# A change to a kernel

A Trainium2 kernel in raw Bass. Each change is traced through the code before it is run; then its result is given, and at the end why.

## The inputs

From the reference program:

~~~python
D_MODEL = 1024
BATCH = 1
SEQ = 256
DEPTH = 2
DEC_BATCH = 8
DEC_SEQ = 4
PAST_LEN = 1024
PAGE_SIZE = 128
N_EVEN = (DEPTH + 1) // 2
N_ODD = DEPTH // 2
H_A = 8
D_A = 64
Q_BLOCK = 128
MIX_A = H_A * D_A
H_B = 4
DK_B = 128
DV_B = 128
CONV_W = 4
DELTA_CHUNK = 64
CONV_DIM = H_B * (2 * DK_B + DV_B)
MIX_B = H_B * DV_B
MIX_EVEN = MIX_A + MIX_B
EVEN_WIDTHS = (MIX_A, MIX_A, MIX_A, H_A, CONV_DIM, H_B, H_B, MIX_B)
EVEN_PROJ = MIX_A * 3 + H_A + CONV_DIM + 2 * H_B + MIX_B
D_C = 2 * D_MODEL
H_C = 8
GD_C = D_C // H_C
CHUNK_C = 128
N_GROUPS = 4
EXPERTS_PER_GROUP = 8
N_EXPERTS = N_GROUPS * EXPERTS_PER_GROUP
TOP_K_INNER = 2
D_EXPERT = 256
EPS = 1e-6
kernel_name = 'fox_deltanet_gmlp_hmoe_step'
~~~

The reference program's inputs, by name, type and shape:

~~~text
x_prompt: float32 [1, 256, 1024]
x_sample: float32 [8, 4, 1024]
cache_k: float32 [1, 80, 128, 8, 64]
cache_v: float32 [1, 80, 128, 8, 64]
cache_logf: float32 [1, 80, 128, 8]
state_delta: float32 [1, 8, 4, 128, 128]
state_conv: float32 [1, 8, 3, 1536]
page_table: int32 [8, 8]
norm_mix: float32 [2, 1024]
norm_ffn: float32 [2, 1024]
norm_final: float32 [1024]
w_in_even: float32 [1, 1024, 3600]
w_out_even: float32 [1, 1024, 1024]
fox_forget_bias: float32 [1, 8]
dn_conv_w: float32 [1, 4, 1536]
dn_a_log: float32 [1, 4]
dn_dt_bias: float32 [1, 4]
dn_norm_w: float32 [1, 128]
w_in_odd: float32 [1, 1024, 4096]
gm_ln_w: float32 [1, 2048]
gm_ln_b: float32 [1, 2048]
gm_spatial_w: float32 [1, 8, 128, 128]
gm_spatial_b: float32 [1, 8, 128]
w_out_odd: float32 [1, 2048, 1024]
moe_router_group: float32 [2, 1024, 4]
moe_router_expert: float32 [2, 1024, 32]
moe_w_gate: float32 [2, 32, 1024, 256]
moe_w_up: float32 [2, 32, 1024, 256]
moe_w_down: float32 [2, 32, 256, 1024]
~~~

## The kernel

This version passes the check below. Parts that the changes do not touch are left out, as marked.

~~~python
from contextlib import ExitStack
import concourse.bass as bass
from concourse import mybir
F32 = mybir.dt.float32
I32 = mybir.dt.int32
ALU = mybir.AluOpType
ACT = mybir.ActivationFunctionType
AX = mybir.AxisListType
P = 128
D = 1024
KD = D // P
TP, NB, QS = 256, 8, 4
TS = NB * QS
T = TP + TS
TOK = [(0, 128), (128, 128), (256, TS)]
EPS = 1e-6
HA, DA = 8, 64
NPAIR = HA // 2
NPAGE, PG = 8, 128
HB, DB = 4, 128
CW = 4
NCT = 12
XC = (CW - 1) + TP + NB * (CW - 1 + QS)
XS = CW - 1 + TP
BIG = 1.0e30
NG, EG = 4, 8
NE = NG * EG
DE = 256
FT = DE // P
C = 96
ROUNDS = T // C
ITERS = ROUNDS * NG
SLOTS = 8
UNIT = 2048
EVEN_UNITS, ODD_UNITS, MOE_UNITS = 18, 24, 3 * EG
DC = 2048
NU = DC // P
HC = 8
SEMS = """x_loaded small_loaded pagetab_loaded consts ss_done rms_done h_ready hT_ps hT_done
# ... lines 40 to 53 left out
def build(nc, t):
    ctx = ExitStack()
    with ctx:
        def sb(name, shape, dt=F32):
            return ctx.enter_context(nc.sbuf_tensor(name, shape, dt))
        s = Named({n: ctx.enter_context(nc.semaphore(n)) for n in SEMS})
        s_w = [ctx.enter_context(nc.semaphore(f"w_slot{i}")) for i in range(SLOTS)]
        s_k = [ctx.enter_context(nc.semaphore(f"k_slot{i}")) for i in range(4)]
        s_v = [ctx.enter_context(nc.semaphore(f"v_slot{i}")) for i in range(4)]
        ps = ctx.enter_context(nc.psum_tensor("ps", [P, 8, 512], F32))
        x = sb("x", [P, 3, D])
        htok = sb("htok", [P, 3, D])
# ... lines 66 to 69 left out
        ident = sb("ident", [P, P])
# ... lines 71 to 89 left out
        def col(i, n=1):
            return sm[:, i:i + n]
        ss, rms, rr, epsb = col(0, 15), col(15, 15), col(30, 15), col(45)
# ... lines 93 to 107 left out
        lsum, lmu, lss, lrs = col(443, 24), col(467, 3), col(470, 3), col(473, 3)
        epsq = col(476)
        fz1 = col(477, 24)
        def wk(off, *dims):
            n = 1
            for d in dims:
                n *= d
            a = work[:, off:off + n]
            if len(dims) == 2:
                return a.rearrange("p (a b) -> p a b", a=dims[0])
            if len(dims) == 3:
                return a.rearrange("p (a b c) -> p a b c", a=dims[0], b=dims[1])
            return a
# ... lines 121 to 124 left out
        A = 10692
# ... lines 126 to 160 left out
        vrow = wk(0, 3, DC)
# ... lines 162 to 166 left out
        sqj = wk(18496, DC)
# ... lines 168 to 171 left out
        M = 18496
        hg = wk(M, KD, C)
        pm = wk(M + 768, 3, C)
# ... lines 175 to 188 left out
        g8 = rt[:, :, 204:212]
        def bc(ap, shape):
            return ap.to_broadcast(shape)
        w_in = t["w_in_even"][0].rearrange("(p k) c -> p k c", k=KD)
# ... lines 193 to 195 left out
        WG, WU, WD = t["moe_w_gate"], t["moe_w_up"], t["moe_w_down"]
        COLS = [1544 + c * 256 for c in range(6)] + [3088, 3344] + [c * 256 for c in range(6)]
# ... lines 198 to 200 left out
        def kview(u):
            return ring[:, u % SLOTS, :].rearrange("p (k c) -> p k c", k=KD)
        def cview(u):
            return ring[:, u % SLOTS, :].rearrange("p (c d) -> p c d", c=2)
        MOE0 = [EVEN_UNITS, EVEN_UNITS + ITERS * MOE_UNITS + ODD_UNITS]
        ODD0 = EVEN_UNITS + ITERS * MOE_UNITS
        def wait_unit(eng, u, it=0):
            eng.wait_ge(s_w[u % SLOTS], 16 * (u // SLOTS + 1) + it * (16 * MOE_UNITS // SLOTS))
        def more(eng, layer):
            eng.wait_ge(s.flag_ready, layer + 1)
            return eng.value_load(flag[0:1, layer:layer + 1], min_val=0, max_val=1)
        def skip_rounds(eng, layer, *counts):
            for sm_, per in counts:
                eng.wait_ge(sm_, (layer * ITERS + NG) * per)
                eng.sem_inc(sm_, (ITERS - NG) * per)
        block = ctx.enter_context(nc.Block())
        @block.sync
        def _(sp):
# ... lines 219 to 221 left out
            def load(u, src, it=0):
                sp.dma_start(ring[:, u % SLOTS, :].rearrange("p (a b) -> p a b", a=src.shape[1]) if len(src.shape) == 3
                             else ring[:, u % SLOTS, :], src).then_inc(s_w[u % SLOTS], 16)
            def even_used(u):
                if u < 14:
                    sp.wait_ge(s.proj_ps, 2 * (u + 1))
                else:
                    sp.wait_ge(s.w_used, u - 13)
            def odd_used(j):
                if j < 8:
                    sp.wait_ge(s.gm_v_ps, 3 * (j + 1))
                elif j < 16:
                    sp.wait_ge(s.gm_u_ps, 2 * (j - 7))
                else:
                    sp.wait_ge(s.w_used, 4 + j - 15)
            def moe_used(layer, it, j):
                n = (it + layer * ITERS) * EG + j // 3 + 1
                sp.wait_ge((s.g_used, s.gu_ps, s.dn_used)[j % 3], n)
            def moe_load(layer, group, it, j):
                e = group * EG + j // 3
                w = (WG, WU, WD)[j % 3][layer, bass.ds(e, 1)]
                load(MOE0[layer] + j, w.rearrange("e (p k) f -> p (e k f)", p=P))
# ... lines 244 to 268 left out
                def first_groups(r):
                    with sp.Fori(0, NG - 1) as g:
                        it = g + r * NG
                        for j in range(SLOTS, MOE_UNITS + SLOTS):
                            moe_used(layer, it, j - SLOTS)
                            if j < MOE_UNITS:
                                moe_load(layer, g, it, j)
                            else:
                                moe_load(layer, g + 1, it + 1, j - MOE_UNITS)
                def last_group(r, last):
                    it = r * NG + NG - 1
                    for j in range(SLOTS, MOE_UNITS + (0 if last else SLOTS)):
                        moe_used(layer, it, j - SLOTS)
                        if j < MOE_UNITS:
                            moe_load(layer, NG - 1, it, j)
                        else:
                            moe_load(layer, 0, it + 1, j - MOE_UNITS)
# ... lines 286 to 304 left out
            sp.wait_ge(s.fin_y, 3)
            sp.dma_start(t["y_prompt"][0, 0:P, :], htok[:, 0, :]).then_inc(s.out_misc, 16)
            sp.dma_start(t["y_prompt"][0, P:TP, :], htok[:, 1, :]).then_inc(s.out_misc, 16)
            sp.dma_start(t["y_sample"].rearrange("b q d -> (b q) d"), htok[0:TS, 2, :]).then_inc(s.out_misc, 16)
            sp.wait_ge(s.out_misc, 16 * 17)
        @block.gpsimd
        def _(pool):
            n = [0]
            def ch(ins):
                n[0] += 1
                ins.then_inc(s.pool_chain, 1)
                pool.wait_ge(s.pool_chain, n[0])
            def sel(ap, pattern, base, cm, fill=0.0, op=ALU.is_ge):
                ch(nc.gpsimd.affine_select(out=ap, in_=ap, compare_op=op, fill=fill, base=base,
                                           pattern=pattern, channel_multiplier=cm))
# ... lines 320 to 362 left out
        def _(pe):
            mm = nc.tensor.matmul
            tr = nc.tensor.transpose
            def transpose_h(n):
                pe.wait_ge(s.h_ready, 3 * (n + 1))
                for k in range(KD):
                    if k >= 4:
                        pe.wait_ge(s.hT_done, KD * n + k - 3)
                    for i, (r0, m) in enumerate(TOK):
                        last = tr(ps[:, k % 4, r0:r0 + m], htok[0:m, i, k::KD], ident[0:m, 0:m])
                    last.then_inc(s.hT_ps, 1)
                pe.wait_ge(s.hT_done, KD * (n + 1))
            def out_proj(u0, units, first_used):
                for j in range(units):
                    wait_unit(pe, u0 + j)
                    w = cview(u0 + j)
                    for c in range(2):
                        lhs = mixT if units == 4 else uT
                        for i, (r0, m) in enumerate(TOK):
                            for hf in range(2):
                                last = mm(ps[0:m, 2 * i + hf, :], lhs[:, 2 * j + c, r0:r0 + m],
                                          w[:, c, 512 * hf:512 * (hf + 1)],
                                          start=(j == 0 and c == 0), stop=(j == units - 1 and c == 1))
                    last.then_inc(s.w_used, 1)
# ... lines 387 to 393 left out
            last.then_inc(s.fz_ps, 1)
            tr(ps[:, 6, 0:48], cwr[0:48, :], ident[0:48, 0:48]).then_inc(s.cw_ps, 1)
            for c in range(NCT):
                last = tr(ps[:, 5, 24 * c:24 * (c + 1)], scin[0:24, P * c:P * (c + 1)], ident[0:24, 0:24])
# ... lines 398 to 425 left out
            def pa_scores(h):
# ... lines 427 to 431 left out
                for qb, c0, nk in ((0, 0, P), (1, P, TP)):
# ... lines 433 to 436 left out
                    if qb:
                        mm(b[:, c0 + P:c0 + nk], bc(nlf[:, 1, h:h + 1], [P, P]), ut,
                           start=False, stop=False, skip_group_check=True)
                    last = mm(b[:, c0 + nk - P:c0 + nk], ident[:, :], negq[:, :], start=False, stop=True,
                              skip_group_check=True)
                last.then_inc(s.pa_s_ps, 1)
            def pa_out(h):
# ... lines 444 to 449 left out
                for j in range(3):
                    last = tr(ps[:, 2 + h % 2, P * j:P * (j + 1)], pP[:, h % 2, P * j:P * (j + 1)], ident[:, :])
                last.then_inc(s.pa_pt_ps, 1)
                pe.wait_ge(s.pa_pt, h + 1)
# ... lines 454 to 467 left out
            def k_transpose(n):
                pe.wait_ge(s_k[n % 4], 16 * (n // 4 + 1))
                if n >= 2:
                    pe.wait_ge(s.kt_done, n - 1)
                for c in range(NPAIR):
                    last = tr(ps[:, 3 + n % 2, P * c:P * (c + 1)], kring[:, n % 4, P * c:P * (c + 1)], ident[:, :])
                last.then_inc(s.kt_ps, 1)
            for grp in range(2):
# ... lines 476 to 499 left out
                for b in range(4 * grp, 4 * grp + 4):
                    for c in range(NPAIR):
                        last = mm(ps[:, 2, 0:TS], qz[:, NPAIR * b + c, :], qkT[:, 4 + c, TP:T],
                                  start=False, stop=(b % 4 == 3 and c == 3), skip_group_check=True)
                last.then_inc(s.sa_s_ps, 1)
                pe.wait_ge(s.sa_p, grp + 1)
                if grp:
                    pe.wait_ge(s.sa_o, 2)
                for j in range(9):
                    m = P if j < 8 else TS
                    if j == 8:
                        last = tr(ps[0:TS, 7, 0:P], sS[:, 1024:1056], ident[:, :])
                    else:
                        last = tr(ps[:, 5 + j // 4, P * (j % 4):P * (j % 4 + 1)], sS[:, P * j:P * (j + 1)], ident[:, :])
                last.then_inc(s.sa_pt_ps, 1)
                pe.wait_ge(s.sa_pt, grp + 1)
                ov = ps[:, 7, 128:256].rearrange("p (b c j) -> p b c j", b=4, c=NPAIR)
                for n in range(32):
# ... lines 518 to 520 left out
                    for c in range(NPAIR):
                        last = mm(ov[:, bl, c, :], vring[:, g % 4, P * c:P * (c + 1)],
                                  sPT[:, pg, 32 * bl + 8 * c:32 * bl + 8 * c + 8], start=(n == 0 and c == 0), stop=False,
                                  skip_group_check=True)
                    last.then_inc(s.vpage_free, 1)
                for bl in range(4):
                    for c in range(NPAIR):
                        last = mm(ov[:, bl, c, :], vtok[0:TS, 2, P * c:P * (c + 1)],
                                  sPT[0:TS, 8, 32 * bl + 8 * c:32 * bl + 8 * c + 8], start=False,
                                  stop=(bl == 3 and c == 3), skip_group_check=True)
                last.then_inc(s.sa_o_ps, 1)
            pe.wait_ge(s.dl_sq, 1)
# ... lines 533 to 539 left out
            for j in range(6):
# ... lines 541 to 543 left out
                for c in range(4):
                    last = tr(ps[0:m, j % 3, P * c:P * (c + 1)], cv[:, (4 if j % 2 == 0 else 8) + c, r0:r0 + m],
                              ident[:, :])
                last.then_inc(s.dl_tok_ps, 1)
            for i in range(3):
                m = TOK[i][1]
                tri = ut if i < 2 else utS
                for h in range(HB):
                    last = mm(ps[:, 3 + i, P * h:P * h + m], bc(gg[0:m, i, h:h + 1], [m, P]), tri,
                              start=True, stop=True)
                last.then_inc(s.dl_R_ps, 1)
# ... lines 555 to 560 left out
            pe.wait_ge(s.dl_tok, 6)
            for i, (r0, m) in enumerate(TOK):
                if i:
                    pe.wait_ge(s.dl_kk, 2 * i)
# ... lines 565 to 591 left out
            pe.wait_ge(s.dl_t, 1 + 2 * nu)
            for i, (r0, m) in enumerate(TOK):
                if i:
                    pe.wait_ge(s.dl_w, 2 * i)
# ... lines 596 to 620 left out
            for h in range(HB):
                last = tr(ps[0:TS, 5, P * h:P * (h + 1)], vsT[:, TS * h:TS * (h + 1)], ident[:, :])
            last.then_inc(s.dl_vt_ps, 1)
            pe.wait_ge(s.dl_vs, 1)
            for h in range(HB):
                b = ps[:, 6 + h % 2, :]
                if h >= 2:
                    pe.wait_ge(s.dl_o, h - 1)
                for i, (r0, m) in enumerate(TOK):
                    mm(b[:, r0:r0 + m], wv[0:m, i, h, :], dQK[0:m, i, h, 0:m], start=(i == 0), stop=False,
                       skip_group_check=True)
                mm(b[:, P:TP], Sp[:, 0, h, :], cv[:, h, P:TP], start=False, stop=False, skip_group_check=True)
                for q in range(NB):
                    last = mm(b[:, TP + QS * q:TP + QS * (q + 1)], S0[:, HB * q + h, :],
                              cv[:, h, TP + QS * q:TP + QS * (q + 1)], start=False, stop=q == NB - 1,
                              skip_group_check=True)
                last.then_inc(s.dl_o_ps, 1)
            pe.wait_ge(s.dl_vexp, NB)
            vx = vexp.rearrange("p b (h e) -> p b h e", h=HB)
            for j in range(8):
                h, q = j // 2, j % 2
                if j >= 2:
                    pe.wait_ge(s.dl_su, j - 1)
                mm(ps[:, j % 2, :], kdt[0:TS, 2, h, :], vx[0:TS, 4 * q:4 * q + 4, h, :], start=True,
                   stop=True).then_inc(s.dl_su_ps, 1)
            pe.wait_ge(s.dl_osq, 1)
            pe.wait_ge(s.dl_st_out, 1)
            for h in range(HB):
                mm(ps[:, 2 + h, 0:T], one, osq[:, h, :], start=True, stop=True).then_inc(s.dl_oss_ps, 1)
            pe.wait_ge(s.dl_mixed, HB)
            pe.wait_ge(s.dl_su, 8)
            pe.wait_ge(s.dl_o, HB)
            out_proj(14, 4, 0)
            def moe(layer, n):
                transpose_h(n)
                for i, (r0, m) in enumerate(TOK):
                    for k in range(KD):
                        last = mm(ps[0:m, 4, 36 * i:36 * i + 36], hT[:, k, r0:r0 + m], wr[:, layer, k, :],
                                  start=k == 0, stop=k == KD - 1)
                last.then_inc(s.rl_ps, 1)
                pe.wait_ge(s.rt_oh, layer + 1)
                for i, (r0, m) in enumerate(TOK):
                    for j in range(i + 1):
                        n_ = TOK[j][1]
                        last = mm(ps[0:m, 5, 4 * i:4 * i + 4], (ut if j == i else one)[0:n_, 0:m], oh4[0:n_, j, :],
                                  start=j == 0, stop=j == i)
                for j in range(3):
                    n_ = TOK[j][1]
                    last = mm(ps[0:1, 5, 16:20], one[0:n_, 0:1], oh4[0:n_, j, :], start=j == 0, stop=j == 2)
                last.then_inc(s.rank_ps, 1)
                pe.wait_ge(s.rank_done, layer + 1)
                def iteration(li):
                    it = li + layer * ITERS
                    pe.wait_ge(s.perm_ready, 3 * it + 3)
                    for k in range(KD):
                        for i, (r0, m) in enumerate(TOK):
                            last = mm(ps[:, k // 4, C * (k % 4):C * (k % 4 + 1)], htok[0:m, i, k::KD], pm[0:m, i, :],
                                      start=i == 0, stop=i == 2)
                    last.then_inc(s.hg_ps, 1)
                    for e in range(EG):
                        for i, (r0, m) in enumerate(TOK):
                            last = mm(ps[:, 6 + e // 4, C * (e % 4):C * (e % 4 + 1)], bc(g8[0:m, i, e:e + 1], [m, P]),
                                      pm[0:m, i, :], start=i == 0, stop=i == 2)
                    last.then_inc(s.gs_ps, 1)
                    for i, (r0, m) in enumerate(TOK):
                        last = tr(ps[0:C, 4, r0:r0 + m], pm[0:m, i, :], ident[0:m, 0:m])
                    last.then_inc(s.pt_ps, 1)
                    pe.wait_ge(s.hg_done, 2 * it + 2)
                    def down(e):
                        u = MOE0[layer] + 3 * e + 2
                        wait_unit(pe, u, li)
                        pe.wait_ge(s.act_done, it * EG + e + 1)
                        if e == 0:
                            pe.wait_ge(s.pt_done, it + 1)
                        w = cview(u)
                        for f in range(FT):
                            for hf in range(2):
                                last = mm(ps[0:C, 4 + hf, :], av[:, e % 2, f, :], w[:, f, 512 * hf:512 * (hf + 1)],
                                          start=(e == 0 and f == 0), stop=(e == EG - 1 and f == FT - 1))
                        last.then_inc(s.dn_used, 1)
                    for e in range(EG):
                        if e >= 2:
                            pe.wait_ge(s.act_done, it * EG + e - 1)
                        b = ps[:, 2 + e % 2, 0:4 * C].rearrange("p (a f c) -> p a f c", a=2, f=FT)
                        for a in range(2):
                            u = MOE0[layer] + 3 * e + a
                            wait_unit(pe, u, li)
                            w = kview(u)
                            for f in range(FT):
                                for k in range(KD):
                                    last = mm(b[:, a, f, :], w[:, k, f::FT], hg[:, k, :], start=k == 0,
                                              stop=k == KD - 1)
                            last.then_inc((s.g_used, s.gu_ps)[a], 1)
                        if e:
                            down(e - 1)
                    down(EG - 1)
                    pe.wait_ge(s.ysb_done, 2 * it + 2)
                    pe.wait_ge(s.gs_done, 2 * it + 2)
                    for j in range(6):
                        i, (r0, m) = j // 2, TOK[j // 2]
                        if j >= 4:
                            pe.wait_ge(s.xadd, it * 6 + j - 3)
                        mm(ps[0:m, (0, 1, 6, 7)[j % 4], :], pmT[0:C, r0:r0 + m], ysb[0:C, 512 * (j % 2):512 * (j % 2 + 1)],
                           start=True, stop=True).then_inc(s.sc_ps, 1)
                with pe.Fori(0, NG) as li:
                    iteration(li)
                with pe.If(more(pe, layer) > 0):
                    with pe.Fori(NG, ITERS) as li:
                        iteration(li)
                with pe.Else():
                    skip_rounds(pe, layer, (s.hg_ps, 1), (s.gs_ps, 1), (s.pt_ps, 1), (s.g_used, EG), (s.gu_ps, EG),
# ... lines 732 to 735 left out
            for j in range(8):
                wait_unit(pe, ODD0 + j)
                w = kview(ODD0 + j)
                for i, (r0, m) in enumerate(TOK):
                    if j >= 2:
                        pe.wait_ge(s.gm_v, 3 * (j - 2) + i + 1)
# ... lines 742 to 746 left out
            for h in range(HC):
                if h == 4:
                    pe.wait_ge(s.ws_done, 4)
                last = tr(ps[:, 6, P * (h % 4):P * (h % 4 + 1)], wsn[:, h, :], ident[:, :])
                last.then_inc(s.ws_ps, 1)
            pe.wait_ge(s.ws_done, 9)
# ... lines 753 to 769 left out
            for c in range(NU):
# ... lines 771 to 774 left out
                mm(b[:, 0:T], cum[0:1, 512:640], bsr[0:1, h, :], start=True, stop=False, skip_group_check=True)
                for i, (r0, m) in enumerate(TOK):
                    last = mm(b[:, r0:r0 + m], vrow[0:m, i, P * c:P * (c + 1)],
                              wmT[:, h, :] if i < 2 else wS[0:TS, h, :], start=False, stop=i == 2,
                              skip_group_check=True)
# ... lines 780 to 784 left out
        def _(act):
            n = [0]
            A_ = nc.scalar.activation
            def ch(ins):
                n[0] += 1
                ins.then_inc(s.act_chain, 1)
                act.wait_ge(s.act_chain, n[0])
# ... lines 792 to 810 left out
            def norm_stats(n_):
                for i, (r0, m) in enumerate(TOK):
                    A_(htok[0:m, i, :], x[0:m, i, :], ACT.Square,
                       accum_out=ss[0:m, 3 * n_ + i:3 * n_ + i + 1]).then_inc(s.ss_done, 1)
                act.wait_ge(s.ss_done, 3 * (n_ + 1))
                A_(rms[:, 3 * n_:3 * n_ + 3], ss[:, 3 * n_:3 * n_ + 3], ACT.Sqrt, scale=1.0 / D,
                   bias=epsb).then_inc(s.rms_done, 1)
            act.wait_ge(s.x_loaded, 48)
            act.wait_ge(s.fz_sig, 1)
            norm_stats(0)
            act.wait_ge(s.fz_abs, 1)
            ch(A_(fa, fa, ACT.Exp, scale=-1.0))
            ch(A_(expa, alog, ACT.Exp))
            ch(A_(fz1.rearrange("p (t c) -> p t c", t=3)[:, :, 0:4], fz3[:, :, 12:16], ACT.Exp, scale=-1.0))
            A_(fb, fa, ACT.Ln, bias=1.0).then_inc(s.fz_ln, 1)
            def silu_conv(c):
                act.wait_ge(s.conv_raw, c + 1)
                A_(cv[:, c, 0:TP], craw[:, c, 0:TP], ACT.Silu)
                A_(cv[:, c, TP:T].rearrange("p (b w) -> p b w", b=NB),
                   craw[:, c, XS:XS + NB * 7].rearrange("p (b w) -> p b w", b=NB)[:, :, 0:4],
                   ACT.Silu).then_inc(s.conv_done, 1)
            for c in range(28):
# ... lines 833 to 840 left out
                elif c < 24:
                    A_(qkT[:, c - 16, :], b[:, 0:T], ACT.Copy, scale=DA ** -0.5 if c < 20 else 1.0)\
                        .then_inc(s.proj_done, 1)
                else:
# ... lines 845 to 853 left out
            act.wait_ge(s.kv_copied, 6)
            for i, (r0, m) in enumerate(TOK):
                for nm, src in (("k", ktok), ("v", vtok)):
                    if i < 2:
# ... lines 858 to 860 left out
                    act.dma_start(dst, src[0:m, i, :]).then_inc(s.out_misc, 16)
            for i, (r0, m) in enumerate(TOK):
                dst = t["logf_prompt"][0, 0, r0:r0 + m] if i < 2 else t["logf_sample"][0].rearrange("b l h -> (b l) h")
                act.dma_start(dst, lf[0:m, i, :]).then_inc(s.out_misc, 16)
            for h in range(HA):
# ... lines 866 to 868 left out
                for qb, c0, nk in ((0, 0, P), (1, P, TP)):
                    j = 2 * h + qb
                    act.wait_ge(s.pa_max, 2 * h + 2)
                    A_(pP[:, h % 2, c0:c0 + nk], b[:, c0:c0 + nk], ACT.Exp, bias=pmax[:, j:j + 1],
                       accum_out=psm[:, j:j + 1]).then_inc(s.pa_exp, 1)
                act.wait_ge(s.pa_pt_ps, h + 1)
                A_(pPT[:, h % 2, :], ps[:, 2 + h % 2, 0:384], ACT.Copy).then_inc(s.pa_pt, 1)
# ... lines 876 to 878 left out
            for grp in range(2):
# ... lines 880 to 885 left out
                act.wait_ge(s.sa_max, grp + 1)
                A_(sS[:, 0:1056], ps[:, 0:3, :].rearrange("p a b -> p (a b)")[:, 0:1056], ACT.Exp, bias=pmax[:, 16 + grp:17 + grp],
                   accum_out=psm[:, 16 + grp:17 + grp]).then_inc(s.sa_exp, 1)
                act.wait_ge(s.sa_pt_ps, grp + 1)
                ch(A_(sPT[:, 0:8, :], ps[:, 5:7, :].rearrange("p a (b c) -> p (a b) c", c=P), ACT.Copy))
                A_(sPT[0:TS, 8, :], ps[0:TS, 7, 0:P], ACT.Copy).then_inc(s.sa_pt, 1)
            act.wait_ge(s.sa_o, 4)
            A_(dsq[:, :, :], cv[:, 0:8, :], ACT.Square).then_inc(s.dl_sq, 1)
            for j in range(8):
                act.wait_ge(s.dl_ss_ps, j + 1)
                A_(dsq[:, j, :], ps[:, j % 4, 0:T], ACT.Sqrt, scale=float(DB) if j < 4 else 1.0,
                   bias=epsq if j < 4 else epsb).then_inc(s.dl_rms, 1)
            for i in range(3):
                m = TOK[i][1]
# ... lines 900 to 912 left out
            act.wait_ge(s.dl_o, HB)
            A_(osq[:, :, :], oT[:, :, :], ACT.Square).then_inc(s.dl_osq, 1)
            for h in range(HB):
                act.wait_ge(s.dl_oss_ps, h + 1)
                A_(osq[:, h, :], ps[:, 2 + h, 0:T], ACT.Sqrt, scale=1.0 / DB, bias=epsb).then_inc(s.dl_orms, 1)
            act.wait_ge(s.dl_st_out, 1)
            act.dma_start(t["delta_prompt"][0, 0].rearrange("h k v -> k h v"), Sp[:, 1]).then_inc(s.out_misc, 16)
            act.wait_ge(s.dl_su, 8)
            act.dma_start(t["delta_sample"][0].rearrange("b h k v -> k (b h) v"), S0[:, :, :]).then_inc(s.out_misc, 16)
            def moe(layer, n_):
                act.wait_ge(s.x_new, 2 * layer + 1)
                norm_stats(n_)
                act.wait_ge(s.rt_e4x, 2 * layer + 1)
                A_(e4, d4, ACT.Exp).then_inc(s.rt_exp2, 1)
                act.wait_ge(s.rt_e4x, 2 * layer + 2)
                A_(ex2, ex2, ACT.Exp).then_inc(s.rt_exp2, 1)
                def iteration(li):
                    it = li + layer * ITERS
                    act.wait_ge(s.gs_ps, it + 1)
                    for e in range(2):
                        A_(gs[:, 4 * e:4 * e + 4, :], ps[:, 6 + e, 0:4 * C].rearrange("p (e c) -> p e c", e=4),
                           ACT.Copy).then_inc(s.gs_done, 1)
                    act.wait_ge(s.pt_ps, it + 1)
                    A_(pmT[0:C, :], ps[0:C, 4, 0:T], ACT.Copy).then_inc(s.pt_done, 1)
                    for e in range(EG):
                        act.wait_ge(s.gu_ps, it * EG + e + 1)
                        if e >= 2:
                            act.wait_ge(s.act_done, it * EG + e - 1)
                        A_(sg[:, e % 2], ps[:, 2 + e % 2, 0:FT * C].rearrange("p (f c) -> p f c", f=FT),
                           ACT.Silu).then_inc(s.silu_done, 1)
                    act.wait_ge(s.dn_used, (it + 1) * EG)
                    for hf in range(2):
                        A_(ysb[0:C, 512 * hf:512 * (hf + 1)], ps[0:C, 4 + hf, :], ACT.Copy).then_inc(s.ysb_done, 1)
                with act.Fori(0, NG) as li:
                    iteration(li)
                with act.If(more(act, layer) > 0):
                    with act.Fori(NG, ITERS) as li:
                        iteration(li)
                with act.Else():
                    skip_rounds(act, layer, (s.gs_done, 2), (s.pt_done, 1), (s.silu_done, EG), (s.ysb_done, 2))
            moe(0, 1)
            act.wait_ge(s.x_new, 2)
            norm_stats(2)
            act.dma_start(wsn[:, :, :], t["gm_spatial_w"][0].rearrange("h t s -> t h s")).then_inc(s.ws_loaded, 16)
            act.dma_start(bsr[0:1, :, 0:P], t["gm_spatial_b"]).then_inc(s.ws_loaded, 16)
            act.dma_start(lnw, t["gm_ln_w"][0:1, :].partition_broadcast(P)).then_inc(s.ws_loaded, 16)
            act.dma_start(lnb, t["gm_ln_b"][0:1, :].partition_broadcast(P)).then_inc(s.ws_loaded, 16)
            for j in range(8):
                for i, (r0, m) in enumerate(TOK):
                    act.wait_ge(s.gm_v_ps, 3 * j + i + 1)
                    A_(vrow[0:m, i, 256 * j:256 * (j + 1)], ps[0:m, 3 * (j % 2) + i, 0:256], ACT.Gelu,
                       accum_out=lsum[0:m, 8 * i + j:8 * i + j + 1]).then_inc(s.gm_v, 1)
            for c in range(NU):
                act.wait_ge(s.gm_u_ps, c + 1)
                A_(uT[:, c, :], ps[:, c % 4, 0:T], ACT.Gelu).then_inc(s.gm_u, 1)
            act.wait_ge(s.gm_sum, 3)
            for i, (r0, m) in enumerate(TOK):
                if i:
                    act.wait_ge(s.gm_sq, i)
                A_(sqj[0:m, :], vrow[0:m, i, :], ACT.Square, accum_out=lss[0:m, i:i + 1]).then_inc(s.gm_sq, 1)
            act.wait_ge(s.gm_sq, 3)
            A_(lrs, lss, ACT.Sqrt, scale=1.0 / DC, bias=epsb).then_inc(s.gm_rms, 1)
            act.wait_ge(s.gm_vn, 3)
            act.dma_start(t["chunk_v"][0].rearrange("b l c -> (b l) c"), vrow[0:TS, 2, :]).then_inc(s.out_misc, 16)
            moe(1, 3)
            act.wait_ge(s.x_new, 4)
            norm_stats(4)
            act.dma_start(work[:, 0:D], t["norm_final"].rearrange("(o d) -> o d", o=1).partition_broadcast(P))\
                .then_inc(s.nf_loaded, 16)
        @block.vector
        def _(dve):
            V = nc.vector
            n = [0]
            def ch(ins):
                n[0] += 1
                ins.then_inc(s.dve_chain, 1)
                dve.wait_ge(s.dve_chain, n[0])
            def norm(n_):
                dve.wait_ge(s.rms_done, n_ + 1)
                ch(V.reciprocal(rr[:, 3 * n_:3 * n_ + 3], rms[:, 3 * n_:3 * n_ + 3]))
                for i, (r0, m) in enumerate(TOK):
                    V.tensor_scalar(htok[0:m, i, :], x[0:m, i, :], rr[0:m, 3 * n_ + i:3 * n_ + i + 1], None,
                                    ALU.mult).then_inc(s.h_ready, 1)
                if n_ == 4:
                    return
                for k in range(KD):
                    dve.wait_ge(s.hT_ps, KD * n_ + k + 1)
                    V.tensor_scalar(hT[:, k, :], ps[:, k % 4, 0:T], nw[:, n_, k:k + 1], None,
                                    ALU.mult).then_inc(s.hT_done, 1)
            V.memset(sm[:, 0:46], 1.0).then_inc(s.kpage_free, 4)
            dve.wait_ge(s.kpage_free, 4)
            ch(V.memset(htok[:, 2, :], 0.0))
            ch(V.memset(epsb, EPS))
            ch(V.memset(epsq, EPS * DB))
            ch(V.memset(fz, 0.0))
            ch(V.memset(lss, 1.0))
            ch(V.memset(gcc[:, 2, :], 0.0))
            ch(V.memset(kdc[:, 2, :], 0.0))
            V.memset(sm[:, 58:62], 0.0).then_inc(s.fz_sig, 1)
            dve.wait_ge(s.small_loaded, 16 * 16)
            norm(0)
            dve.wait_ge(s.fz_ps, 1)
            for i, (r0, m) in enumerate(TOK):
                V.tensor_copy(fz3[0:m, i, :], ps[0:m, 4, 16 * i:16 * i + 16]).then_inc(s.fz_copied, 1)
            dve.wait_ge(s.fz_copied, 3)
            ch(V.tensor_tensor(fz3, fz3, bc(biasrow.rearrange("p (o c) -> p o c", o=1), [P, 3, 16]), ALU.add))
            ch(V.tensor_scalar(fb, fz, -1.0, None, ALU.mult))
            V.tensor_tensor(fa, fz, fb, ALU.max).then_inc(s.fz_abs, 1)
# ... lines 1021 to 1027 left out
            ch(V.scalar_tensor_tensor(gg, fz3[:, :, 8:12], 0.0, fb3[:, :, 8:12], ALU.max, ALU.add))
            ch(V.scalar_tensor_tensor(gg, gg, -1.0, bc(expa.rearrange("p (o c) -> p o c", o=1), [P, 3, 4]),
                                      ALU.mult, ALU.mult))
            ch(V.tensor_scalar(beta, fz1.rearrange("p (t c) -> p t c", t=3)[:, :, 0:4], 1.0, None, ALU.add))
            ch(V.reciprocal(beta, beta))
            V.tensor_copy(lfn[0:TS, :].rearrange("p (b h q) -> p b h q", b=4, h=HA),
                          bc(nlf[0:TS, 2, :].rearrange("p (b h q) -> p b h q", b=1, q=1), [TS, 4, HA, QS]))\
                .then_inc(s.neglogf, 1)
            dve.wait_ge(s.cw_ps, 1)
# ... lines 1037 to 1044 left out
            W_ = XC - 3
# ... lines 1046 to 1093 left out
            for g in range(2):
                last = V.tensor_copy(eg[0:TS, g, :].rearrange("p (b h q) -> p b h q", b=4, h=HA),
                                     bc(ident[0:TS, 16 * g:16 * g + 16].rearrange("p (b h q) -> p b h q", h=1, q=QS),
                                        [TS, 4, HA, QS]))
            last.then_inc(s.qz_ready, 1)
            for grp in range(2):
# ... lines 1100 to 1102 left out
                V.tensor_scalar(lfx[:, :, :].rearrange("p n (b q) -> p (n b) q", q=QS),
                                bc(lfp[:, grp].rearrange("p n (b q) -> p (n b) q", q=1), [P, NPAGE * 32, QS]),
                                -1.0, None, ALU.mult).then_inc(s.ks_done, 1)
                dve.wait_ge(s.sa_s_ps, grp + 1)
# ... lines 1107 to 1146 left out
            dve.wait_ge(s.dl_kk, 6)
            idb = bc(ident[:, :].rearrange("p (o c) -> p o c", o=1), [P, HB, P])
            for i in range(3):
                ch(V.tensor_copy(dT[:, i], idb))
# ... lines 1151 to 1154 left out
            for l in range(7):
                for i in ((0, 1, 2) if l < 2 else (0, 1)):
                    m = TOK[i][1]
                    nu += 1
                    V.tensor_tensor(dMT[0:m, i, :, 0:m], dLT[0:m, i, :, 0:m],
                                    bc(lvl[0:m, l, 0:m].rearrange("p (o c) -> p o c", o=1), [m, HB, m]),
                                    ALU.mult).then_inc(s.dl_mt, 1)
                    dve.wait_ge(s.dl_u_ps, nu)
                    pv = lambda b: ps[0:m, b, :].rearrange("p (h c) -> p h c", h=HB)[:, :, 0:m]
                    V.tensor_tensor(dU[0:m, i, :, 0:m], pv(0),
                                    bc(beta[0:m, i, :].rearrange("p (h o) -> p h o", o=1), [m, HB, m]),
                                    ALU.mult).then_inc(s.dl_u, 1)
                    dve.wait_ge(s.dl_t_ps, nu)
# ... lines 1168 to 1174 left out
            for i in range(3):
                m = TOK[i][1]
                cb = lambda a: bc(a[0:m, i, :].rearrange("p (h o) -> p h o", o=1), [m, HB, P])
                V.tensor_tensor(vb[0:m, i], vdt[0:m, i], cb(beta), ALU.mult)
                ch(V.tensor_tensor(kbe[0:m, i], kdt[0:m, i], cb(bex), ALU.mult))
                last = V.tensor_tensor(kdt[0:m, i], kdt[0:m, i], cb(kdc), ALU.mult)
            last.then_inc(s.dl_scaled, 2)
            dve.wait_ge(s.dl_eR, 3)
            for i, (r0, m) in enumerate(TOK):
                last = V.tensor_tensor(cv[:, 0:HB, r0:r0 + m], cv[:, 0:HB, r0:r0 + m], eR[:, i, :, 0:m], ALU.mult)
            last.then_inc(s.dl_qdec, 1)
# ... lines 1186 to 1195 left out
            V.tensor_tensor(wv[:, 1], wv[:, 1], hv(3), ALU.subtract).then_inc(s.dl_v1, 1)
            ch(V.tensor_tensor(Sp[:, 1], Sp[:, 0], bc(eR[:, 1, :, P - 1:P], [P, HB, P]), ALU.mult))
            dve.wait_ge(s.dl_s_ps, 2)
            V.tensor_tensor(Sp[:, 1], Sp[:, 1], hv(2), ALU.add).then_inc(s.dl_st_out, 1)
# ... lines 1200 to 1210 left out
            for h in range(HB):
                last = V.tensor_tensor(S04[:, :, h, :], S04[:, :, h, :],
                                       bc(eR[:, 2, h, QS - 1:TS:QS].rearrange("p (b o) -> p b o", o=1), [P, NB, P]),
                                       ALU.mult)
            ch(last)
# ... lines 1216 to 1226 left out
            def add_out(used, sem_value):
                dve.wait_ge(s.w_used, used)
                for i, (r0, m) in enumerate(TOK):
                    for hf in range(2):
                        last = V.tensor_tensor(x[0:m, i, 512 * hf:512 * (hf + 1)], x[0:m, i, 512 * hf:512 * (hf + 1)],
                                               ps[0:m, 2 * i + hf, :], ALU.add)
                last.then_inc(s.x_new, 1)
                dve.wait_ge(s.x_new, sem_value)
            add_out(4, 1)
            def first_of(dst, eq, width, base):
                rv = bc(rev[:, NE - width:NE].rearrange("p (o c) -> p o c", o=1), [P, 3, width])
                ch(V.tensor_tensor(eq, eq, rv, ALU.mult))
                ch(V.tensor_reduce(mr, eq, AX.X, ALU.max))
                ch(V.tensor_tensor(dst, eq, bc(mr, [P, 3, width]), ALU.is_equal))
            def moe(layer, n_):
                norm(n_)
                dve.wait_ge(s.rl_ps, layer + 1)
                dve.wait_ge(s.out_misc, 16 * 13)
                ch(V.memset(lg, 0.0))
                for i, (r0, m) in enumerate(TOK):
                    ch(V.tensor_copy(lg[0:m, i, :], ps[0:m, 4, 36 * i:36 * i + 36]))
                ch(V.tensor_reduce(m4, lg[:, :, 0:NG], AX.X, ALU.max))
                V.tensor_tensor(d4, lg[:, :, 0:NG], bc(m4, [P, 3, NG]), ALU.subtract).then_inc(s.rt_e4x, 1)
                dve.wait_ge(s.rt_e4x, 2 * layer + 1)
                ch(V.tensor_scalar(eq4, d4, 0.0, None, ALU.is_ge))
                dve.wait_ge(s.rt_exp2, 2 * layer + 1)
                ch(V.tensor_reduce(s4, e4, AX.X, ALU.add))
                first_of(oh4, eq4, NG, 0)
                ch(V.tensor_scalar(pen, oh4, BIG, -BIG, ALU.mult, ALU.add))
                for g in range(NG):
                    last = V.tensor_tensor(lem[:, :, EG * g:EG * (g + 1)], lg[:, :, NG + EG * g:NG + EG * (g + 1)],
                                           bc(pen[:, :, g:g + 1], [P, 3, EG]), ALU.add)
                last.then_inc(s.rt_oh, 1)
                dve.wait_ge(s.rt_oh, layer + 1)
                ch(V.tensor_reduce(v1, lem, AX.X, ALU.max))
                ch(V.tensor_tensor(eqa, lem, bc(v1, [P, 3, NE]), ALU.is_equal))
                first_of(oh1, eqa, NE, 0)
                ch(V.scalar_tensor_tensor(lem, oh1, -2.0 * BIG, lem, ALU.mult, ALU.add))
                ch(V.tensor_reduce(v2, lem, AX.X, ALU.max))
                ch(V.tensor_tensor(eqa, lem, bc(v2, [P, 3, NE]), ALU.is_equal))
                first_of(oh2, eqa, NE, 0)
                V.tensor_tensor(ex2, v2, v1, ALU.subtract).then_inc(s.rt_e4x, 1)
                dve.wait_ge(s.rt_exp2, 2 * layer + 2)
                ch(V.tensor_scalar(w1, ex2, 1.0, None, ALU.add))
                ch(V.tensor_tensor(w1, w1, s4, ALU.mult))
                ch(V.reciprocal(w1, w1))
                ch(V.tensor_tensor(w2, w1, ex2, ALU.mult))
                ch(V.tensor_tensor(oh1, oh1, bc(w1, [P, 3, NE]), ALU.mult))
                ch(V.tensor_tensor(oh2, oh2, bc(w2, [P, 3, NE]), ALU.mult))
                ch(V.tensor_tensor(oh1, oh1, oh2, ALU.add))
                ch(V.tensor_tensor(oh2[:, :, 0:16], oh1[:, :, 0:16], oh1[:, :, 16:32], ALU.add))
                ch(V.tensor_tensor(g8, oh2[:, :, 0:8], oh2[:, :, 8:16], ALU.add))
                dve.wait_ge(s.rank_ps, layer + 1)
                ch(V.tensor_reduce(gmax, ps[0:1, 5, 16:20], AX.X, ALU.max))
                V.tensor_scalar(flag[:, layer:layer + 1], gmax, float(C), None, ALU.is_gt).then_inc(s.flag_ready, 1)
                ch(V.memset(rk, 0.0))
                for i, (r0, m) in enumerate(TOK):
                    ch(V.tensor_copy(rk[0:m, i, :], ps[0:m, 5, 4 * i:4 * i + 4]))
                ch(V.tensor_scalar(rk2, rk, float(C), float((NG - 1) * C), ALU.is_gt, ALU.mult))
                ch(V.tensor_scalar(eq4, rk, float(2 * C), float((NG - 1) * C), ALU.is_gt, ALU.mult))
                ch(V.tensor_tensor(rk, rk, rk2, ALU.add))
                ch(V.tensor_tensor(rk, rk, eq4, ALU.add))
                for g in range(NG):
                    last = V.tensor_scalar(rk[:, :, g:g + 1], rk[:, :, g:g + 1], float(C * g - 1), None, ALU.add)
                ch(last)
                ch(V.tensor_tensor(rk, rk, oh4, ALU.mult))
                ch(V.tensor_reduce(pos, rk, AX.X, ALU.add))
                V.tensor_copy(iota[:, 1, :], iota[:, 0, :]).then_inc(s.rank_done, 1)
                dve.wait_ge(s.rank_done, layer + 1)
                def iteration(li):
                    it = li + layer * ITERS
                    for i, (r0, m) in enumerate(TOK):
                        V.tensor_scalar(pm[0:m, i, :], iota[0:m, 1, :], pos[0:m, i, :], None,
                                        ALU.is_equal).then_inc(s.perm_ready, 1)
                    dve.wait_ge(s.hg_ps, it + 1)
                    for k in range(2):
                        V.tensor_tensor(hg[:, 4 * k:4 * k + 4, :], ps[:, k, 0:4 * C].rearrange("p (k c) -> p k c", k=4),
                                        bc(nw[:, n_, 4 * k:4 * k + 4].rearrange("p (k o) -> p k o", o=1), [P, 4, C]),
                                        ALU.mult).then_inc(s.hg_done, 1)
                    dve.wait_ge(s.gs_done, 2 * it + 2)
                    for e in range(EG):
                        dve.wait_ge(s.silu_done, it * EG + e + 1)
                        V.tensor_tensor(a1[:, e % 2], ps[:, 2 + e % 2, FT * C:2 * FT * C]
                                        .rearrange("p (f c) -> p f c", f=FT), sg[:, e % 2], ALU.mult)\
                            .then_inc(s.moe_chain, 1)
                        dve.wait_ge(s.moe_chain, it * (EG + 1) + e + 1)
                        if e >= 2:
                            dve.wait_ge(s.dn_used, it * EG + e - 1)
                        V.tensor_tensor(av[:, e % 2], a1[:, e % 2],
                                        bc(gs[:, e, :].rearrange("p (o c) -> p o c", o=1), [P, FT, C]),
                                        ALU.mult).then_inc(s.act_done, 1)
                    V.tensor_scalar(iota[:, 1, :], iota[:, 1, :], float(C), None, ALU.add).then_inc(s.moe_chain, 1)
                    for j in range(6):
                        i, (r0, m) = j // 2, TOK[j // 2]
                        xs = x[0:m, i, 512 * (j % 2):512 * (j % 2 + 1)]
                        dve.wait_ge(s.sc_ps, it * 6 + j + 1)
                        V.tensor_tensor(xs, xs, ps[0:m, (0, 1, 6, 7)[j % 4], :], ALU.add).then_inc(s.xadd, 1)
                    dve.wait_ge(s.moe_chain, it * (EG + 1) + EG + 1)
                    dve.wait_ge(s.xadd, it * 6 + 6)
                with dve.Fori(0, NG) as li:
                    iteration(li)
                with dve.If(more(dve, layer) > 0):
                    with dve.Fori(NG, ITERS) as li:
                        iteration(li)
                with dve.Else():
                    skip_rounds(dve, layer, (s.perm_ready, 3), (s.hg_done, 2), (s.moe_chain, EG + 1), (s.act_done, EG), (s.xadd, 6))
                V.memset(cwc[:, 0:1], 0.0).then_inc(s.x_new, 1)
            moe(0, 1)
            norm(2)
            for h in range(HC):
                dve.wait_ge(s.ws_ps, 4 * (h // 4 + 1))
                V.tensor_tensor(wmT[:, h, :], ps[:, 6, P * (h % 4):P * (h % 4 + 1)], ut, ALU.mult).then_inc(s.ws_done, 1)
            V.tensor_copy(rep[0:QS], bc(ident[0:QS, 0:QS].rearrange("p (o q) -> p o q", o=1), [QS, NB, QS]))\
                .then_inc(s.ws_done, 1)
            dve.wait_ge(s.ws_loaded, 64)
# ... lines 1342 to 1347 left out
            for h in range(HC):
                V.tensor_tensor(wS[0:TS, h, :].rearrange("p (b q) -> p b q", b=NB),
                                bc(wrep[0:TS, QS * h:QS * (h + 1)].rearrange("p (o q) -> p o q", o=1), [TS, NB, QS]),
                                same.rearrange("p (b q) -> p b q", b=NB), ALU.mult).then_inc(s.wrep_done, 1)
            dve.wait_ge(s.gm_v, 24)
            for i, (r0, m) in enumerate(TOK):
                ch(V.tensor_reduce(lmu[0:m, i:i + 1], lsum[0:m, 8 * i:8 * i + 8], AX.X, ALU.add))
                ch(V.tensor_scalar(lmu[0:m, i:i + 1], lmu[0:m, i:i + 1], 1.0 / DC, None, ALU.mult))
                V.tensor_scalar(vrow[0:m, i, :], vrow[0:m, i, :], lmu[0:m, i:i + 1], None,
                                ALU.subtract).then_inc(s.gm_sum, 1)
            dve.wait_ge(s.gm_rms, 1)
            ch(V.reciprocal(lrs, lrs))
            for i, (r0, m) in enumerate(TOK):
                ch(V.scalar_tensor_tensor(vrow[0:m, i, :], vrow[0:m, i, :], lrs[0:m, i:i + 1], lnw[0:m, :],
                                          ALU.mult, ALU.mult))
                V.tensor_tensor(vrow[0:m, i, :], vrow[0:m, i, :], lnb[0:m, :], ALU.add).then_inc(s.gm_vn, 1)
            dve.wait_ge(s.gm_u, NU)
            for c in range(NU):
# ... lines 1366 to 1371 left out
            dve.wait_ge(s.h_ready, 15)
            for i, (r0, m) in enumerate(TOK):
                V.tensor_tensor(htok[0:m, i, :], htok[0:m, i, :], work[0:m, 0:D], ALU.mult).then_inc(s.fin_y, 1)
OUTS = [("y_prompt", (1, TP, D)), ("y_sample", (NB, QS, D)), ("k_prompt", (1, 1, TP, HA, DA)),
        ("v_prompt", (1, 1, TP, HA, DA)), ("logf_prompt", (1, 1, TP, HA)), ("delta_prompt", (1, 1, HB, DB, DB)),
        ("conv_prompt", (1, 1, CW - 1, NCT * P)), ("k_sample", (1, NB, QS, HA, DA)), ("v_sample", (1, NB, QS, HA, DA)),
        ("logf_sample", (1, NB, QS, HA)), ("delta_sample", (1, NB, HB, DB, DB)),
        ("conv_sample", (1, NB, CW - 1, NCT * P)), ("chunk_v", (1, NB, QS, DC))]
def kernel(**inputs):
    import numpy as np
# ... lines 1382 to 1385 left out
    for name, value in inputs.items():
        a = np.ascontiguousarray(value)
        arrays[f"in_{name}"] = a
        t[name] = nc.dram_tensor(f"in_{name}", a.shape, mybir.dt.from_np(a.dtype), kind="ExternalInput").ap()
    for name, shape in OUTS:
        t[name] = nc.dram_tensor(f"out_{name}", shape, F32, kind="ExternalOutput").ap()
# ... lines 1392 to 1395 left out
~~~

## The check

Each version is built for the chip and then run in the instruction-level simulator with its race detector on. The run must end, and the outputs must be finite and agree with the reference within bounds. A version can fail by a data race, a semaphore race, a deadlock, NaN or inf, wrong values, a read of memory that it has not written, or a refusal by the build. The simulator fills memory that was never written with NaN and refuses most reads of bytes that still belong to an earlier tile.

## Change 1, to the kernel above

~~~diff
--- before.py
+++ after.py
@@ -674,16 +674,16 @@
                     pe.wait_ge(s.perm_ready, 3 * it + 3)
                     for k in range(KD):
                         for i, (r0, m) in enumerate(TOK):
-                            last = mm(ps[:, k // 4, C * (k % 4):C * (k % 4 + 1)], htok[0:m, i, k::KD], pm[0:m, i, :],
+                            last = mm(ps[:, k // 4, C * (k % 4):C * (k % 4 + 1)], htok[:, i, k::KD], pm[:, i, :],
                                       start=i == 0, stop=i == 2)
                     last.then_inc(s.hg_ps, 1)
                     for e in range(EG):
                         for i, (r0, m) in enumerate(TOK):
-                            last = mm(ps[:, 6 + e // 4, C * (e % 4):C * (e % 4 + 1)], bc(g8[0:m, i, e:e + 1], [m, P]),
-                                      pm[0:m, i, :], start=i == 0, stop=i == 2)
+                            last = mm(ps[:, 6 + e // 4, C * (e % 4):C * (e % 4 + 1)], bc(g8[:, i, e:e + 1], [P, P]),
+                                      pm[:, i, :], start=i == 0, stop=i == 2)
                     last.then_inc(s.gs_ps, 1)
                     for i, (r0, m) in enumerate(TOK):
-                        last = tr(ps[0:C, 4, r0:r0 + m], pm[0:m, i, :], ident[0:m, 0:m])
+                        last = tr(ps[0:C, 4, r0:r0 + P], pm[:, i, :], ident[:, :])
                     last.then_inc(s.pt_ps, 1)
                     pe.wait_ge(s.hg_done, 2 * it + 2)
                     def down(e):
@@ -963,15 +963,14 @@
                     A_(vrow[0:m, i, 256 * j:256 * (j + 1)], ps[0:m, 3 * (j % 2) + i, 0:256], ACT.Gelu,
                        accum_out=lsum[0:m, 8 * i + j:8 * i + j + 1]).then_inc(s.gm_v, 1)
             for c in range(NU):
+                if c >= 1 and c <= 3:
+                    i, m = c - 1, TOK[c - 1][1]
+                    act.wait_ge(s.gm_sum, i + 1)
+                    if i:
+                        act.wait_ge(s.gm_sq, i)
+                    A_(sqj[0:m, :], vrow[0:m, i, :], ACT.Square, accum_out=lss[0:m, i:i + 1]).then_inc(s.gm_sq, 1)
                 act.wait_ge(s.gm_u_ps, c + 1)
                 A_(uT[:, c, :], ps[:, c % 4, 0:T], ACT.Gelu).then_inc(s.gm_u, 1)
-            act.wait_ge(s.gm_sum, 3)
-            for i, (r0, m) in enumerate(TOK):
-                if i:
-                    act.wait_ge(s.gm_sq, i)
-                A_(sqj[0:m, :], vrow[0:m, i, :], ACT.Square, accum_out=lss[0:m, i:i + 1]).then_inc(s.gm_sq, 1)
-            act.wait_ge(s.gm_sq, 3)
-            A_(lrs, lss, ACT.Sqrt, scale=1.0 / DC, bias=epsb).then_inc(s.gm_rms, 1)
             act.wait_ge(s.gm_vn, 3)
             act.dma_start(t["chunk_v"][0].rearrange("b l c -> (b l) c"), vrow[0:TS, 2, :]).then_inc(s.out_misc, 16)
             moe(1, 3)
@@ -1291,6 +1290,7 @@
                 ch(last)
                 ch(V.tensor_tensor(rk, rk, oh4, ALU.mult))
                 ch(V.tensor_reduce(pos, rk, AX.X, ALU.add))
+                ch(V.memset(pm[:, 2, :], 0.0))
                 V.tensor_copy(iota[:, 1, :], iota[:, 0, :]).then_inc(s.rank_done, 1)
                 dve.wait_ge(s.rank_done, layer + 1)
                 def iteration(li):
~~~

### Trace

1. Hunks in order.
 - H1a (PE, `iteration`): the `hg` matmul takes `htok[:, i, k::KD]` and `pm[:, i, :]`, 128 rows instead of `m`; banks 0–1.
 - H1b: the gate matmul takes `bc(g8[:, i, e:e + 1], [P, P])` and `pm[:, i, :]`; banks 6–7.
 - H1c: the transpose writes `ps[0:C, 4, r0:r0 + P]` from `pm[:, i, :]` with the full `ident`; bank 4.
 - H2a (ACT): the three `Square` passes (`sqj`, `lss`, `gm_sum`, `gm_sq`) move into the `uT` loop at c = 1, 2, 3.
 - H2b: the block after that loop goes: the waits `gm_sum` 3 and `gm_sq` 3, and `A_(lrs, lss, ACT.Sqrt, ...).then_inc(s.gm_rms, 1)`.
 - H3 (DVE): `ch(V.memset(pm[:, 2, :], 0.0))` before `rank_done`.

2. H1a shapes. For i = 0, 1, m = 128, so nothing alters. For i = 2, m was 32 and the contraction is now 128. Stationary [128, 128], moving [128, 96], output [128, 96]. Bank columns for k = 7 are 288:384, inside 512. Legal.

3. Who writes rows 32–127 of `htok[:, 2, :]`? `ch(V.memset(htok[:, 2, :], 0.0))` at DVE's start writes all rows, and the printed norms and `norm_stats` write only `htok[0:m, i, :]`. On the printed lines these rows stay zero, and the memset is chained far ahead of `h_ready`, which PE has waited for. Closed.

4. Who writes rows 32–127 of `pm[:, 2, :]`? H3 writes zero over all 128 rows. `ch` waits for `dve_chain`, then `iteration` overwrites rows 0–31 with `V.tensor_scalar(pm[0:m, i, :], ...)` and increments `perm_ready`. PE waits `3 * it + 3`: 3 at it = 0, 6 at it = 1, and 3 × 12 + 3 = 39 at layer 1's first trip if C = 96 gives ROUNDS = 288 // 96 = 3 and ITERS = 12. TP + TS = 288, so this holds. The later trips leave rows 32–127 at zero, because only rows 0–31 are rewritten. The memset precedes the first `perm_ready` of its layer on the waited chain. Closed.

5. Could the memset collide with an older user of that part of `work`? `pm` begins at M + 768 = 19264, and pm tile 2 covers 19456–19551. In layer 0, DVE has passed `rank_ps`, which PE raises after `out_proj`, and has passed `out_misc` 16 × 13. In layer 1 the same columns belong to `sqj` (18496–20543), written by ACT. Its completion used to reach DVE through `gm_sq` 3 then `gm_rms`. That link is now touched by H2b and is taken up in step 9.

6. H1b: what lies in rows 32–127 of `g8` for i = 2? `ch(V.memset(lg, 0.0))` covers all rows, and the following routing operations work on full-row operands. With a zero logit row, `d4` = 0, `e4` = 1, `s4` = 4, `ex2` = exp(0) = 1 where the two top logits tie, `w1` = 1/8. These values are finite. Multiplied by the zero rows of `pm` they add 0. `bc(...)` to [128, 128] matches the 128-row contraction. Closed.

7. H1c: for i = 2, the output columns are 256:384 in bank 4, 384 of 512, with 96 partitions. Input [128, 96] and identity [128, 128] agree. Columns 288:384 receive zeros and are not read by `A_(pmT[0:C, :], ps[0:C, 4, 0:T], ...)`, since T = 288. The wider write stays in the same bank and quadrants as before, so the same waits cover it. `down` waits `pt_done` before bank 4 is reused. Closed.

8. H2a waits. c = 1: `gm_sum` 1, no `gm_sq` wait. c = 2: `gm_sum` 2, `gm_sq` 1. c = 3: `gm_sum` 3, `gm_sq` 2. The middle trip c = 8 and last c = 15 add nothing. Each Square reads `vrow[0:m, i, :]` after the matching subtraction on DVE. DVE's `gm_sum` needs `gm_v` 24, which ACT issues in the earlier loop. Does DVE reach `gm_sum` without needing `gm_u` from trips beyond c = 0? It first needs `ws_ps` from PE and some unprinted lines (1342–1347). Whether PE issues its `gm_u_ps` matmuls before or after the `ws` transposes is in lines 742–746 or 753–769, which are left out; this cannot be settled here, and the verdict does not need it.

9. H2b: who raises `gm_rms` now? The only printed increment of it was the removed line `A_(lrs, lss, ACT.Sqrt, scale=1.0 / DC, bias=epsb).then_inc(s.gm_rms, 1)`. No added line carries it: the moved block increments only `gm_sq`. The ACT span from the `uT` loop to `moe(1, 3)` is printed whole and now runs straight from the loop to `act.wait_ge(s.gm_vn, 3)`.

10. Who waits for it? DVE still has `dve.wait_ge(s.gm_rms, 1)` directly after the `gm_sum` loop; the diff leaves that line. The semaphore value stays at 0. DVE stops there and never issues `ch(V.reciprocal(lrs, lrs))` or the three additions `...then_inc(s.gm_vn, 1)`.

11. Does ACT get past that? If it finishes the `uT` loop, it stands at `act.wait_ge(s.gm_vn, 3)` with `gm_vn` at 0, since the increments lie behind DVE's wait. So ACT waits on DVE for `gm_vn`, while DVE waits on `gm_rms`, which no engine will raise. Could a later ACT instruction raise it? `moe(1, 3)` and `norm_stats(4)` raise `ss_done`, `rms_done` and others, not `gm_rms`. Layer 1 of the mixture never starts, and sync waits at `fin_y` 3 for ever. The race question of step 5 is never reached, because DVE does not get to `moe(1, 3)`.

12. Does anything fail earlier? Layer 0's mixture runs H1 and H3 without fault on the printed lines (steps 2–7), so the run should reach the odd layer's normalisation. The missing square root would also leave `lrs` without its value, but the wait stops DVE before any read.

13. Weighing. The hang at `gm_rms` holds on every schedule. The possible circular wait of step 8 would also be a hang, slightly sooner. Both give the same kind of failure. Only an unseen second increment of `gm_rms` would save the run, and nothing printed hints at one. The forecast is a deadlock, with DVE at `gm_rms` and ACT at `gm_vn` or earlier.

Verdict before the run: it deadlocks (chance of passing: 2 in 100).

### Result

The version deadlocked.

~~~text
DeadlockException: Deadlock detected!
simulate(): machine quiescent with 12 timeline(s) still parked — deadlock:
  The program has branches, so an instruction said to be still to come may never run.
  Core 0: DVE is stuck at I-9451 (Reciprocal, kernel.py:1359): gm_rms (Sem206) is 0 and must be >= 1. Nothing found on this core adds to it.
  Core 0: PL is stuck at I-9936 (EventSemaphore): barrier_Pool_Activation_PE_DVE_SP_gather (Sem96) is 0 and must be >= 4. SP I-9933 (Drain, just after kernel.py:308) would add 1, but comes 241 instructions after I-1437, where SP is stuck; 3 more instructions would add to it.
  Core 0: ACT is stuck at I-8125 (DMACopy, kernel.py:975): gm_vn (Sem207) is 0 and must be >= 3. DVE I-9455 (TensorTensor, kernel.py:1363) would add 1, but comes 2 instructions after I-9451, where DVE is stuck; 2 more instructions would add to it.
  Core 0: SP is
~~~

## Trying a fix

Steps 9 to 11 found this. DVE stands at the `Reciprocal` of `lrs` with `gm_rms` at 0 of 1; ACT stands at `gm_vn`, 0 of 3. H2b removed the `Sqrt` that raises `gm_rms`. A repair must restore it behind `gm_sq` 3.

~~~diff
--- before.py
+++ after.py
@@ -972,4 +972,6 @@
                 act.wait_ge(s.gm_u_ps, c + 1)
                 A_(uT[:, c, :], ps[:, c % 4, 0:T], ACT.Gelu).then_inc(s.gm_u, 1)
+            act.wait_ge(s.gm_sq, 3)
+            A_(lrs, lss, ACT.Sqrt, scale=1.0 / DC, bias=epsb).then_inc(s.gm_rms, 1)
             act.wait_ge(s.gm_vn, 3)
             act.dma_start(t["chunk_v"][0].rearrange("b l c -> (b l) c"), vrow[0:TS, 2, :]).then_inc(s.out_misc, 16)
~~~

ACT reached `gm_vn` in the failed run, so the moved squares and all 16 `uT` trips were issued and step 8's circular wait is absent. The three squares bring `gm_sq` to 3, the root raises `gm_rms`, and DVE proceeds to three `gm_vn` increments. The same chain orders `sqj` before layer 1's `pm` memset. The remaining risk is a fault in layer 1's widened matmuls or an unseen overlap with the earlier squares; both look unlikely. Chance of passing: 93 in 100.

The patched version passed the check.

The pass confirms that the restored producer frees both engines and that the moved squares and widened matmuls run through layer 1; no hunk was tested alone, and the patched version was not run on a chip. The patch cures the fault and adds no order beyond the kernel before the change. As in the kernel before the change, the root follows all 16 `uT` trips, so DVE's normalisation cannot begin among them.

## Why change 1 failed

The deciding rule is that a wait needs an increment that can run. The diff removes the only printed increment of `gm_rms` and leaves DVE's wait for it, and the message finds nothing else that adds to it. Before the change, the square root itself carried the increment, so one line gave DVE both the value of `lrs` and the signal to read it.

The kernel would be expected to hang on a chip too. The Trainium skill's page on debugging hangs lists unsatisfiable semaphore waits among the usual causes of kernel hangs. The chip case is not run.

The trace in hindsight. The trace's forecast was right, and by the right cause. Steps 9 and 10 decided it.

Step 11 is false in "sync waits at `fin_y` 3 for ever". The message puts SP at I-1437, 241 instructions before its Drain, while three DMAs and one wait are printed after the `fin_y` wait. SP is therefore stopped earlier.

Step 8 left a possible circular wait open, resting on left-out lines. The failed run settles it: ACT got through the whole `uT` loop to the `gm_vn` wait. The patched version keeps the moved `Square` passes and passes. It also reaches the race question of step 5, where the wait for `gm_sq` 3 and the restored increment order the squares before layer 1's `pm` memset.

To carry over. When a block that holds semaphore increments is moved, list every instruction and increment of the old block, and check that each wait that is left, on any engine, still has its producer.
